# Encoder layer: layer norm, gated short convolution, windowed attention, output projection

A Trainium2 kernel in Tile, and a series of changes to it. Each change is traced through the code, then its result is given.

The prologue normalises and transposes `x` into `xT`, held as a high and a low float32r part, and 247 input steps, the first seven inside the prologue and steps 0 and 1 unsplit through `first_mm`, stream weight pieces through `load`, `split` and `mm` or `mm_pair`. Chunks 12 to 24 have 11 steps each: five plain pieces and six pairs, where `sums` builds weight sums on the vector engine and `mm_pair` does a Strassen-like product into `pacc` banks that `pair_sums` recombines. Finished chunks feed attention (pool `pa`), then the gated convolution (pool `pc`), and their results go to the DRAM tiles `yd`, all but the last convolution group's, come back through `y_load` and overwrite `xT`. A second loop of 64 steps multiplies by the output weights and applies the final layer norm. Work is issued pass by pass, with `at` deferring functions to later passes; tracked dependencies and slot counts order the engines.

## The reference

~~~python
import jax, jax.numpy as jnp
from jax import lax
import numpy as np
D_MODEL = 4096
BATCH = 1
SEQ = 256
DEPTH = 1
MIX_WIDTH = D_MODEL
CONV_WIDTH = MIX_WIDTH // 2
ATTN_WIDTH = MIX_WIDTH - CONV_WIDTH
HEAD_DIM = 128
N_Q_HEADS = ATTN_WIDTH // HEAD_DIM
N_KV_HEADS = max(1, N_Q_HEADS // 4)
GQA_GROUP = N_Q_HEADS // N_KV_HEADS
KV_WIDTH = N_KV_HEADS * HEAD_DIM
WINDOW = 128
BLOCK = 128
DN_ALPHA = (2.0 * DEPTH) ** 0.25
DN_BETA = (8.0 * DEPTH) ** -0.25
LN_EPS = 1e-5
NEG_INF = -1e30
OFF_CB = 0
OFF_CC = OFF_CB + CONV_WIDTH
OFF_CH = OFF_CC + CONV_WIDTH
OFF_CZ = OFF_CH + CONV_WIDTH
OFF_Q = OFF_CZ + CONV_WIDTH
OFF_K = OFF_Q + ATTN_WIDTH
OFF_V = OFF_K + KV_WIDTH
OFF_AZ = OFF_V + KV_WIDTH
PROJ_WIDTH = OFF_AZ + ATTN_WIDTH
kernel_name = "hybrid_shortconv_swa_deepnorm_encoder"
def layer_norm(x, g, b):
    xf = x.astype(jnp.float32)
    mu = jnp.mean(xf, axis=-1, keepdims=True)
    var = jnp.mean(jnp.square(xf - mu), axis=-1, keepdims=True)
    y = (xf - mu) * lax.rsqrt(var + LN_EPS) * g.astype(jnp.float32) + b.astype(jnp.float32)
    return y.astype(x.dtype)
def alibi_slopes(n_heads):
    h = jnp.arange(1, n_heads + 1, dtype=jnp.float32)
    return jnp.exp2(-8.0 * h / n_heads)
def centred_short_conv(u, w):
    up = jnp.pad(u, ((0, 0), (1, 1), (0, 0)))
    return up[:, :-2] * w[0] + up[:, 1:-1] * w[1] + up[:, 2:] * w[2]
def banded_window_attention(q, k, v, sink):
    b, s, _ = q.shape
    nb = s // BLOCK
    qb = q.reshape(b, nb, BLOCK, N_KV_HEADS, GQA_GROUP, HEAD_DIM).astype(jnp.float32)
    def band(t):
        t = t.reshape(b, nb, BLOCK, N_KV_HEADS, HEAD_DIM).astype(jnp.float32)
        tp = jnp.pad(t, ((0, 0), (1, 1), (0, 0), (0, 0), (0, 0)))
        return jnp.concatenate([tp[:, :-2], tp[:, 1:-1], tp[:, 2:]], axis=2)
    kb, vb = band(k), band(v)
    scores = jnp.einsum("bnqhgd,bnkhd->bnhgqk", qb, kb) * (HEAD_DIM ** -0.5)
    blk = jnp.arange(nb, dtype=jnp.int32)[:, None]
    q_pos = blk * BLOCK + jnp.arange(BLOCK, dtype=jnp.int32)[None, :]
    k_pos = (blk - 1) * BLOCK + jnp.arange(3 * BLOCK, dtype=jnp.int32)[None, :]
    dist = jnp.abs(q_pos[:, :, None] - k_pos[:, None, :])
    valid = (dist <= WINDOW) & (k_pos[:, None, :] >= 0) & (k_pos[:, None, :] < s)
    slopes = alibi_slopes(N_Q_HEADS).reshape(N_KV_HEADS, GQA_GROUP)
    bias = -slopes[None, None, :, :, None, None] * dist[None, :, None, None].astype(jnp.float32)
    scores = jnp.where(valid[None, :, None, None], scores + bias, NEG_INF)
    sink_l = sink.astype(jnp.float32).reshape(1, 1, N_KV_HEADS, GQA_GROUP, 1, 1)
    m = jnp.maximum(jnp.max(scores, axis=-1, keepdims=True), sink_l)
    p = jnp.exp(scores - m)
    denom = jnp.sum(p, axis=-1, keepdims=True) + jnp.exp(sink_l - m)
    out = jnp.einsum("bnhgqk,bnkhd->bnqhgd", p / denom, vb)
    return out.reshape(b, s, ATTN_WIDTH).astype(q.dtype)
def hybrid_layer(x, w_in, conv_w, sink, w_out, ln_g, ln_b):
    p = x @ w_in
    c_b = p[..., OFF_CB:OFF_CC]
    c_c = p[..., OFF_CC:OFF_CH]
    c_h = p[..., OFF_CH:OFF_CZ]
    c_z = p[..., OFF_CZ:OFF_Q]
    a_q = p[..., OFF_Q:OFF_K]
    a_k = p[..., OFF_K:OFF_V]
    a_v = p[..., OFF_V:OFF_AZ]
    a_z = p[..., OFF_AZ:PROJ_WIDTH]
    y_conv = c_b * centred_short_conv(c_c * c_h, conv_w) * jax.nn.silu(c_z)
    y_attn = banded_window_attention(a_q, a_k, a_v, sink) * jax.nn.silu(a_z)
    y = jnp.concatenate([y_conv, y_attn], axis=-1) @ w_out
    return layer_norm(DN_ALPHA * x + y, ln_g, ln_b)
def setup_inputs(seed: int = 0) -> dict:
    key = jax.random.key(seed)
    ks = jax.random.split(key, 10)
    x = jax.random.normal(ks[0], (BATCH, SEQ, D_MODEL), jnp.float32)
    emb_ln_g = 1.0 + 0.02 * jax.random.normal(ks[1], (D_MODEL,), jnp.float32)
    emb_ln_b = 0.02 * jax.random.normal(ks[2], (D_MODEL,), jnp.float32)
    col_scale = (jnp.ones((PROJ_WIDTH,), jnp.float32)
                 .at[OFF_CH:OFF_CZ].set(DN_BETA)
                 .at[OFF_V:OFF_AZ].set(DN_BETA))
    w_in = (jax.random.normal(ks[3], (DEPTH, D_MODEL, PROJ_WIDTH), jnp.float32)
            * (D_MODEL ** -0.5) * col_scale)
    conv_w = jax.random.normal(ks[4], (DEPTH, 3, CONV_WIDTH), jnp.float32) * (3.0 ** -0.5)
    sink = 0.5 * jax.random.normal(ks[5], (DEPTH, N_Q_HEADS), jnp.float32)
    w_out = (jax.random.normal(ks[6], (DEPTH, MIX_WIDTH, D_MODEL), jnp.float32)
             * (MIX_WIDTH ** -0.5) * DN_BETA)
    ln_g = 1.0 + 0.02 * jax.random.normal(ks[7], (DEPTH, D_MODEL), jnp.float32)
    ln_b = 0.02 * jax.random.normal(ks[8], (DEPTH, D_MODEL), jnp.float32)
    return {"x": x, "emb_ln_g": emb_ln_g, "emb_ln_b": emb_ln_b, "w_in": w_in,
            "conv_w": conv_w, "sink": sink, "w_out": w_out, "ln_g": ln_g, "ln_b": ln_b}
def reference(x, emb_ln_g, emb_ln_b, w_in, conv_w, sink, w_out, ln_g, ln_b):
    h = layer_norm(x, emb_ln_g, emb_ln_b)
    for l in range(DEPTH):
        h = hybrid_layer(h, w_in[l], conv_w[l], sink[l], w_out[l], ln_g[l], ln_b[l])
    return h
_drawn_inputs = setup_inputs
def setup_inputs(seed=0):
    import zlib
    import numpy as np
    out = dict(_drawn_inputs(seed))
    spreads = {}
    factors = {'emb_ln_g': 2.707, 'emb_ln_b': 2.752, 'sink': 64.0, 'ln_g': 7.968, 'ln_b': 7.991}
    for name, (base, spread) in spreads.items():
        noise = np.random.default_rng([zlib.crc32(name.encode()), seed]).standard_normal(out[name].shape)
        drawn = base * np.exp(spread * noise) if base else spread * noise
        out[name] = __import__('jax').numpy.asarray(drawn.astype(out[name].dtype))
    for name, factor in factors.items():
        out[name] = (out[name] * factor).astype(out[name].dtype)
    return out
~~~

## The kernel

This version passes the check below.

~~~python
import math
from contextlib import ExitStack
import concourse.bass as bass
import concourse.tile as tile
from concourse import mybir
from concourse._compat import with_exitstack
F32 = mybir.dt.float32
F32R = mybir.dt.float32r
AF = mybir.ActivationFunctionType
ALU = mybir.AluOpType
AX = mybir.AxisListType
P = 128
D = 4096
S = 256
KT = D // P
HEADS = 16
GROUP = 4
CONV_T = 16
WINDOW = 128
LN_EPS = 1e-5
ALPHA = 2.0 ** 0.25
NEG = -1e32
HK = KT // 2
PIECE = HK * P
CHUNKS = [512] * 7 + [256] * 2
Y_ORDER = list(range(16, 32)) + list(range(16))
C_CB, C_CC, C_CH, C_CZ, C_Q, C_K, C_V, C_AZ = 0, 4, 8, 12, 16, 20, 21, 22
NG = HEADS // GROUP
W = 512
PK = PIECE // W
NPC = KT // PK
IN_ORDER = [C_K, C_V]
for _g in range(NG):
    IN_ORDER += [C_AZ + _g, C_Q + _g]
for _c in range(NG):
    IN_ORDER += [C_CC + _c, C_CH + _c, C_CZ + _c, C_CB + _c]
NS = 6
HW = W // 2
HT = S // 2
S_FIRST = IN_ORDER.index(C_CZ)
S_LAST = len(IN_ORDER) - 2
S_UNITS = "s S s S S s S s S S s".split()
def units(ci):
    if not S_FIRST <= ci <= S_LAST:
        return [("in", ci, q) for q in range(NPC)]
    q, p, us = 2 * NS // PK, 0, []
    for u in S_UNITS:
        if u == "s":
            us.append(("in", ci, q))
            q += 1
        else:
            us.append(("pair", ci, p))
            p += 1
    assert q == NPC and p == NS
    return us
IN_STEPS = [u for ci in range(len(IN_ORDER)) for u in units(ci)]
IN_PIECES = [u[1:] for u in IN_STEPS if u[0] == "in"]
IN_PAIRS = [u[1:] for u in IN_STEPS if u[0] == "pair"]
N_IN = len(IN_STEPS)
@with_exitstack
def encoder_kernel(ctx: ExitStack, tc: tile.TileContext, x, emb_g, emb_b, wi, ws, conv_w, sink, wo, ln_g, ln_b, out):
    nc = tc.nc
    PSUM = bass.MemoryType.PSUM
    const = ctx.enter_context(tc.tile_pool(name="const", bufs=1))
    wpool = ctx.enter_context(tc.tile_pool(name="wpool", bufs=3))
    small = ctx.enter_context(tc.tile_pool(name="small", bufs=4))
    ps_acc = ctx.enter_context(tc.tile_pool(name="ps_acc", bufs=4, space=PSUM))
    pps = ExitStack()
    ps_att = pps.enter_context(tc.tile_pool(name="ps_att", bufs=4, space=PSUM))
    ps_p = None
    dram = ctx.enter_context(tc.tile_pool(name="dram", bufs=1, space=bass.MemoryType.DRAM))
    yd = [dram.tile([P, GROUP, S], F32, name=f"yd{q}") for q in range(NPC - 1)]
    ctx.enter_context(tc.manual_schedule())
    steps = list(IN_STEPS)
    chunks = []
    c0 = 0
    for w in CHUNKS:
        pk = PIECE // w
        chunks.append((c0, w, pk, len(steps)))
        for q in range(KT // pk):
            steps.append(("out", c0 * KT // PIECE, q))
        c0 += w
    raw, wh, wl = {}, {}, {}
    def load(j, to=None):
        if j >= len(steps):
            return
        kind, a, b = steps[j]
        if to is None:
            to = raw[j] = wpool.tile([P, PIECE], F32, name="wraw")
        if kind == "pair":
            nc.sync.dma_start(out=to[:, 0:4 * HW], in_=ws[IN_PAIRS.index((a, b))])
        else:
            nc.sync.dma_start(out=to, in_=wi[IN_PIECES.index((a, b))] if kind == "in" else wo[a + b])
    def sums(j):
        if j >= len(steps) or steps[j][0] != "pair":
            return
        r = raw[j].rearrange("p (b w) -> p b w", w=HW)
        nc.vector.tensor_tensor(r[:, 4:6, :], r[:, 1:3, :], r[:, 0:1, :].to_broadcast([P, 2, HW]), op=ALU.add)
        nc.vector.tensor_tensor(r[:, 6, :], r[:, 5, :], r[:, 1, :], op=ALU.add)
        nc.vector.tensor_tensor(r[:, 7, :], r[:, 6, :], r[:, 3, :], op=ALU.add)
    def part(j, t):
        return t[:, HW:] if steps[j][0] == "pair" else t
    def split_hi(j):
        over = j == len(steps) - 1
        wh[j] = wpool.tile([P, PIECE], F32R, name="whi", tag="wraw" if over else "whi")
        nc.scalar.activation(part(j, wh[j]), part(j, raw[j]), AF.Copy)
    def split_lo(j):
        over = j == len(steps) - 1
        wl[j] = wpool.tile([P, PIECE], F32R, name="wlo", tag="wraw" if over else "wlo")
        nc.vector.tensor_tensor(part(j, wl[j]), part(j, raw.pop(j)), part(j, wh[j]).bitcast(F32), op=ALU.subtract)
    def split(j):
        if j < len(steps):
            split_hi(j)
            split_lo(j)
    ident = const.tile([P, P], F32, name="ident")
    nc.gpsimd.memset(ident, 1.0)
    nc.gpsimd.affine_select(ident, ident, pattern=[[1, P]], base=0, channel_multiplier=-1,
                            compare_op=ALU.is_equal, fill=0.0)
    g_c = const.tile([P, KT], F32, name="g_c")
    b_c = const.tile([P, KT], F32, name="b_c")
    cw = const.tile([P, CONV_T, 3], F32, name="cw")
    sk = const.tile([P, HEADS], F32, name="sk")
    xT = const.tile([P, KT, 2 * S], F32R, name="xT")
    musd = const.tile([P, 2, 4], F32, name="musd")
    eps_t = const.tile([P, 1], F32, name="eps_t")
    nc.vector.memset(eps_t, LN_EPS)
    acc = {}
    def mm(j):
        _, ci, q = steps[j]
        hi, lo = wh.pop(j), wl.pop(j)
        first = j == 0 or steps[j - 1][1] != ci
        last = j == N_IN - 1 or steps[j + 1][1] != ci
        for k in range(PK):
            kt = q * PK + k
            for i in range(2):
                if first and k == 0:
                    acc[ci, i] = ps_acc.tile([P, W], F32, name="acc")
                a = acc[ci, i]
                xh, xl = xT[:, kt, i * P:(i + 1) * P], xT[:, kt, S + i * P:S + (i + 1) * P]
                hk, lk = hi[:, k * W:(k + 1) * W], lo[:, k * W:(k + 1) * W]
                nc.tensor.matmul(a, xh, hk, start=(first and k == 0), stop=False)
                nc.tensor.matmul(a, xh, lk, start=False, stop=False)
                nc.tensor.matmul(a, xl, hk, start=False, stop=(last and k == PK - 1))
    pacc, SC = {}, None
    def mm_pair(j):
        _, ci, p = steps[j]
        hi, lo = (t.pop(j).rearrange("p (b w) -> p b w", w=HW) for t in (wh, wl))
        if p == 0:
            for k in range(2):
                pacc[ci, k] = ps_p.tile([P, 2, HW], F32, name="pacc")
        a, b = 2 * p, 2 * p + 1
        x = lambda kt, i: (xT[:, kt, i * HT:(i + 1) * HT], xT[:, kt, S + i * HT:S + (i + 1) * HT])
        sc = lambda k: (SC[:, p, 0, k, :], SC[:, p, 1, k, :])
        p0, p1, c0, c1 = pacc[ci, 0], pacc[ci, 1], acc[ci, 0], acc[ci, 1]
        for (ah, al), w, o, opens, closes in (
                (x(a, 0), 2, p0[:, 0, :], True, False), (x(b, 0), 3, c0[:, 0:HW], False, False),
                (sc(3), 1, c0[:, HW:W], False, False), (x(b, 1), 7, c1[:, 0:HW], False, False),
                (sc(0), 5, p1[:, 1, :], True, False), (sc(1), 6, p0[:, 1, :], False, True),
                (sc(2), 4, p1[:, 0, :], False, True)):
            nc.tensor.matmul(o, ah, hi[:, w, :], start=(opens and p == 0), stop=False)
            nc.tensor.matmul(o, ah, lo[:, w, :], start=False, stop=False)
            nc.tensor.matmul(o, al, hi[:, w, :], start=False, stop=(closes and p == NS - 1))
    def small_chain(dst, w):
        sd = small.tile([P, w], F32, name="sd")
        nc.scalar.activation(sd, dst[:, :, 1], AF.Sqrt, bias=eps_t)
        v = small.tile([P, w], F32, name="v")
        nc.vector.tensor_scalar(v, dst[:, :, 1], LN_EPS, -0.5, op0=ALU.add, op1=ALU.mult)
        y0 = small.tile([P, w], F32, name="y0")
        nc.vector.reciprocal(y0, sd)
        t = small.tile([P, w], F32, name="t")
        nc.vector.tensor_tensor(t, y0, y0, op=ALU.mult)
        nc.vector.tensor_tensor(t, t, v, op=ALU.mult)
        nc.vector.scalar_tensor_tensor(dst[:, :, 2], t, 1.5, y0, op0=ALU.add, op1=ALU.mult)
        nc.vector.scalar_tensor_tensor(dst[:, :, 3], dst[:, :, 0], -1.0, dst[:, :, 2], op0=ALU.mult, op1=ALU.mult)
    with tc.tile_pool(name="pro", bufs=1) as pro:
        warm = small.tile([P, 1], F32, name="sd")
        nc.scalar.activation(warm, eps_t, AF.Sqrt)
        xs = [pro.tile([P, D], F32, name=f"x{i}") for i in range(2)]
        hT = pro.tile([P, KT, S], F32, name="hT")
        def x_load(i):
            for c0, c1 in ((0, 1024), (1024, 2048), (2048, 3072), (3072, 3584), (3584, 4096)):
                nc.sync.dma_start(out=xs[i][:, c0:c1], in_=x[i * P:(i + 1) * P, c0:c1])
        first = [wpool.tile([P, PIECE], F32, name=f"first{j}", tag="whi") for j in range(2)]
        x_load(0)
        nc.sync.dma_start(out=g_c, in_=emb_g)
        nc.sync.dma_start(out=b_c, in_=emb_b)
        load(0, first[0])
        load(1, first[1])
        x_load(1)
        for j in range(2, 4):
            load(j)
        nc.sync.dma_start(out=cw, in_=conv_w)
        nc.sync.dma_start(out=sk, in_=bass.AP(tensor=sink.tensor, offset=sink.offset, ap=[[0, P], [1, HEADS]]))
        load(4)
        NQ = KT // 4
        st = [pro.tile([P, NQ, 6], F32, name=f"st{i}") for i in range(2)]
        def stats(i, c):
            nc.vector.bn_stats(st[i][:, c, :], xs[i][:, c * 512:(c + 1) * 512])
        def stats_end(i):
            nc.vector.bn_aggr(musd[:, i, 0:2], st[i])
            small_chain(musd[:, i:i + 1, :], 1)
        def norm(i, q):
            sl = slice(q * 512, (q + 1) * 512)
            nc.vector.tensor_scalar(xs[i][:, sl], xs[i][:, sl], musd[:, i, 0:1], musd[:, i, 2:3],
                                    op0=ALU.subtract, op1=ALU.mult)
        def transp(i, q, pool, name):
            pt = pool.tile([P, 4, P], F32, name=name)
            for k in range(4):
                kt = q * 4 + k
                nc.tensor.transpose(pt[:, k, :], xs[i][:, kt * P:(kt + 1) * P], ident)
            return pt
        def turned1(i, q, pt):
            for k in range(4):
                kt = q * 4 + k
                nc.scalar.activation(hT[:, kt, i * P:(i + 1) * P], pt[:, k, :], AF.Identity, scale=g_c[:, kt:kt + 1],
                                     bias=b_c[:, kt:kt + 1])
        pair = {}
        def transp2(q, tiles=(0, 1)):
            for half in range(2):
                if tiles[0] == 0:
                    pair[q, half] = ps_att.tile([P, 2, S], F32, name="att")
                for k in range(2):
                    kt = q * 4 + half * 2 + k
                    for i in tiles:
                        nc.tensor.transpose(pair[q, half][:, k, i * P:(i + 1) * P], xs[i][:, kt * P:(kt + 1) * P],
                                            ident)
        def turned2(q):
            for half in range(2):
                pt = pair.pop((q, half))
                for k in range(2):
                    kt = q * 4 + half * 2 + k
                    nc.scalar.activation(hT[:, kt, :], pt[:, k, :], AF.Identity, scale=g_c[:, kt:kt + 1],
                                         bias=b_c[:, kt:kt + 1])
        for i in range(2):
            acc[0, i] = ps_acc.tile([P, W], F32, name="acc")
        def first_mm(q, i):
            for k in range(PK):
                kt = q * PK + k
                nc.tensor.matmul(acc[0, i], hT[:, kt, i * P:(i + 1) * P], first[q][:, k * W:(k + 1) * W],
                                 start=(kt == 0), stop=False)
        def x_split(q):
            sl = slice(q * 4, q * 4 + 4)
            nc.vector.tensor_copy(xT[:, sl, 0:S], hT[:, sl, :])
            nc.vector.tensor_tensor(xT[:, sl, S:2 * S], hT[:, sl, :], xT[:, sl, 0:S].bitcast(F32), op=ALU.subtract)
        for c in range(NQ):
            stats(0, c)
        stats_end(0)
        wu = ps_att.tile([P, 512], F32, name="att")
        for _ in range(2):
            nc.tensor.matmul(wu, ident, xs[0][:, 3072:3584], start=True, stop=True)
        t0 = []
        for q in range(2):
            norm(0, q)
            t0.append(transp(0, q, ps_att, "att"))
        for q in range(2):
            turned1(0, q, t0[q])
            first_mm(q, 0)
        for q in range(2, NQ):
            norm(0, q)
        for c in range(NQ):
            stats(1, c)
        transp2(2, (0,))
        transp2(3, (0,))
        stats_end(1)
        split_hi(2)
        for q in range(NQ):
            norm(1, q)
        t1 = [transp(1, q, ps_acc, "acc") for q in range(2)]
        transp2(2, (1,))
        turned1(1, 0, t1[0])
        first_mm(0, 1)
        transp2(3, (1,))
        turned1(1, 1, t1[1])
        first_mm(1, 1)
        turned2(2)
        split_lo(2)
        load(5)
        x_split(2)
        turned2(3)
        x_split(3)
        split(3)
        load(6)
        transp2(4)
        mm(2)
        turned2(4)
        x_split(4)
        split(4)
        load(7)
        transp2(5)
        mm(3)
        turned2(5)
        x_split(5)
        split(5)
        load(8)
        transp2(6)
        mm(4)
        turned2(6)
        x_split(6)
        split(6)
        load(9)
        transp2(7)
        mm(5)
        turned2(7)
        x_split(7)
        split(7)
        load(10)
        mm(6)
        split(8)
        load(11)
        x_split(0)
        split(9)
        load(12)
        x_split(1)
    n_pro = 7
    tab = const.tile([P, 2, S], F32, name="tab")
    ph = ExitStack()
    pa = ph.enter_context(tc.tile_pool(name="pa", bufs=1))
    def build_tab():
        ti = pa.tile([P, 2, S], F32, name="ti", tag="s")
        nc.gpsimd.iota(ti, pattern=[[-P, 2], [1, S]], base=0, channel_multiplier=-1,
                       allow_small_or_imprecise_dtypes=True)
        tf = pa.tile([P, 2, S], F32, name="tf", tag="p", bufs=3)
        nc.vector.tensor_scalar(tf, ti, -1.0, None, op0=ALU.mult)
        nc.vector.tensor_tensor(tf, tf, ti, op=ALU.max)
        nc.vector.tensor_scalar(ti, tf, float(WINDOW), NEG, op0=ALU.is_gt, op1=ALU.mult)
        nc.vector.tensor_tensor(tab, ti, tf, op=ALU.subtract)
    def token_tile(pool, name, ci, func, scale=1.0):
        t = pool.tile([P, 2, W], F32, name=name, tag="tm")
        for i in range(2):
            nc.scalar.activation(t[:, i, :], acc.pop((ci, i)), func, scale=scale)
        return t
    def turned(t):
        banks = []
        for b in range(2):
            ps = ps_att.tile([P, 2, S], F32, name="att")
            for c in range(2):
                for i in range(2):
                    nc.tensor.transpose(ps[:, c, i * P:(i + 1) * P], t[:, i, (2 * b + c) * P:(2 * b + c + 1) * P], ident)
            banks.append(ps)
        return banks
    def halves(hi, lo, src):
        nc.scalar.activation(hi, src, AF.Copy)
        nc.vector.tensor_tensor(lo, src, hi.bitcast(F32), op=ALU.subtract)
    st_ = {}
    kT = pa.tile([P, NG, 2, S], F32R, name="kT")
    v = pa.tile([P, 2, 2, W], F32R, name="v")
    def end_k(ci, g):
        st_["k"] = token_tile(pa, "k", ci, AF.Copy)
    def k_turn(g):
        for b, ps in enumerate(turned(st_.pop("k"))):
            halves(kT[:, 2 * b:2 * b + 2, 0, :], kT[:, 2 * b:2 * b + 2, 1, :], ps)
    def end_v(ci, g):
        for i in range(2):
            halves(v[:, i, 0, :], v[:, i, 1, :], acc.pop((ci, i)))
    def end_z(ci, g):
        st_["z"] = token_tile(pa, "z", ci, AF.Silu)
    def z_turn(g):
        zT = st_["zT"] = pa.tile([P, GROUP, S], F32, name="zT")
        for b, ps in enumerate(turned(st_.pop("z"))):
            nc.scalar.activation(zT[:, 2 * b:2 * b + 2, :], ps, AF.Copy)
    def end_q(ci, g):
        st_["q"] = token_tile(pa, "q", ci, AF.Copy, P ** -0.5)
    def q_turn(g):
        for b, ps in enumerate(turned(st_.pop("q"))):
            q = st_["q", b] = pa.tile([P, 2, 2, S], F32R, name="qhl", bufs=2)
            halves(q[:, 0, :, :], q[:, 1, :, :], ps)
    def scores(h):
        g, a = h // GROUP, h % 2
        q = st_["q", h % GROUP // 2]
        s_ps = ps_att.tile([P, 2, S], F32, name="att")
        for b in range(2):
            o = s_ps[:, b, :]
            qh, ql = q[:, 0, a, b * P:(b + 1) * P], q[:, 1, a, b * P:(b + 1) * P]
            nc.tensor.matmul(o, qh, kT[:, g, 0, :], start=True, stop=False)
            nc.tensor.matmul(o, qh, kT[:, g, 1, :], start=False, stop=False)
            nc.tensor.matmul(o, ql, kT[:, g, 0, :], start=False, stop=True)
        slope = 2.0 ** (-8.0 * (h + 1) / HEADS)
        s = pa.tile([P, 2, S], F32, name="s")
        nc.vector.scalar_tensor_tensor(s, tab, slope, s_ps, op0=ALU.mult, op1=ALU.add)
        m = small.tile([P, 2], F32, name="m")
        nc.vector.tensor_reduce(m, s, axis=AX.X, op=ALU.max)
        nm = small.tile([P, 2], F32, name="nm")
        nc.vector.tensor_scalar(nm, m, sk[:, h:h + 1], -1.0, op0=ALU.max, op1=ALU.mult)
        p = pa.tile([P, 2, S], F32, name="p", bufs=3)
        den = small.tile([P, 2], F32, name="den")
        es = small.tile([P, 2], F32, name="es")
        for b in range(2):
            nc.scalar.activation(p[:, b, :], s[:, b, :], AF.Exp, bias=nm[:, b:b + 1], accum_out=den[:, b:b + 1])
        nc.scalar.activation(es, nm, AF.Exp, bias=sk[:, h:h + 1])
        nc.vector.tensor_tensor(den, den, es, op=ALU.add)
        rd = small.tile([P, 2], F32, name="rd")
        nc.vector.reciprocal(rd, den)
        for b in range(2):
            nc.vector.tensor_scalar(p[:, b, :], p[:, b, :], rd[:, b:b + 1], None, op0=ALU.mult)
        st_["p", h] = p
    def p_tr(h):
        p = st_.pop(("p", h))
        t_ps = ps_att.tile([P, 2, S], F32, name="att")
        for kb in range(2):
            for b in range(2):
                nc.tensor.transpose(t_ps[:, kb, b * P:(b + 1) * P], p[:, b, kb * P:(kb + 1) * P], ident)
        t = st_["pT", h] = pa.tile([P, 2, 2, S], F32R, name="pT", bufs=2)
        halves(t[:, 0, :, :], t[:, 1, :, :], t_ps)
    def pv(h):
        t, g = st_.pop(("pT", h)), h // GROUP
        o_ps = ps_att.tile([P, S], F32, name="att")
        for kb in range(2):
            vh, vl = v[:, kb, 0, g * P:(g + 1) * P], v[:, kb, 1, g * P:(g + 1) * P]
            nc.tensor.matmul(o_ps, vh, t[:, 0, kb, :], start=(kb == 0), stop=False)
            nc.tensor.matmul(o_ps, vh, t[:, 1, kb, :], start=False, stop=False)
            nc.tensor.matmul(o_ps, vl, t[:, 0, kb, :], start=False, stop=(kb == 1))
        if h % GROUP == 0:
            st_["ya"] = pa.tile([P, GROUP, S], F32, name="ya")
        nc.vector.tensor_tensor(st_["ya"][:, h % GROUP, :], o_ps, st_["zT"][:, h % GROUP, :], op=ALU.mult)
        if h % GROUP == GROUP - 1:
            nc.sync.dma_start(out=yd[g], in_=st_["ya"])
    pc = None
    def open_pc():
        nonlocal pc, SC, ps_att, ps_p
        ph.close()
        pc = ph.enter_context(tc.tile_pool(name="pc", bufs=1))
        SC = pc.tile([P, NS, 2, 4, HT], F32R, name="SC")
        pps.close()
        ps_att = pps.enter_context(tc.tile_pool(name="ps_att2", bufs=2, space=PSUM))
        ps_p = pps.enter_context(tc.tile_pool(name="ps_p", bufs=2, space=PSUM))
    def x_sums(q):
        sl = slice(4 * q, 4 * q + 4)
        xf = pc.tile([P, 2, 2, S], F32, name="xf", tag="ug")
        nc.vector.tensor_tensor(xf.rearrange("p r k t -> p (r k) t"), xT[:, sl, 0:S].bitcast(F32),
                                xT[:, sl, S:2 * S].bitcast(F32), op=ALU.add)
        a11, a12, a21, a22 = (xf[:, :, k, i * HT:(i + 1) * HT] for i in range(2) for k in range(2))
        s = pc.tile([P, 2, 4, HT], F32, name="s", tag="t")
        for k, o0, o1, op in ((0, a21, a22, ALU.subtract), (1, s[:, :, 0, :], a11, ALU.subtract),
                              (2, a11, a21, ALU.subtract), (3, a12, s[:, :, 1, :], ALU.add)):
            nc.vector.tensor_tensor(s[:, :, k, :], o0, o1, op=op)
        for r in range(2):
            halves(SC[:, 2 * q + r, 0, :, :], SC[:, 2 * q + r, 1, :, :], s[:, r, :, :])
    def pair_sums(ci):
        e = st_["e", ci] = pc.tile([P, 2, 2, HW], F32, name="e")
        u2 = pc.tile([P, HW], F32, name="u2")
        p0, p1 = (pacc.pop((ci, k)) for k in range(2))
        nc.scalar.activation(e[:, 0, 0, :], p0[:, 0, :], AF.Copy)
        nc.vector.tensor_tensor(u2, e[:, 0, 0, :], p0[:, 1, :], op=ALU.add)
        nc.vector.tensor_tensor(e[:, 1, 0, :], u2, p1[:, 0, :], op=ALU.add)
        nc.vector.tensor_tensor(e[:, 0, 1, :], p1[:, 1, :], u2, op=ALU.subtract)
        nc.vector.tensor_tensor(e[:, 1, 1, :], p1[:, 1, :], e[:, 1, 0, :], op=ALU.subtract)
    def whole(t, ci):
        e = st_.pop(("e", ci))
        for i in range(2):
            nc.vector.tensor_tensor(t[:, i, :], acc.pop((ci, i)), e[:, i, :, :].rearrange("p b w -> p (b w)"),
                                    op=ALU.add)
    def conv_tile(name, ci, func):
        if ("e", ci) not in st_:
            return token_tile(pc, name, ci, func)
        t = pc.tile([P, 2, W], F32, name=name, tag="tm")
        whole(t, ci)
        if func is not AF.Copy:
            nc.scalar.activation(t, t, func)
        return t
    def product(name, ci, t):
        u = pc.tile([P, 2, W], F32, name=name, tag="ug")
        if ("e", ci) in st_:
            whole(u, ci)
            nc.vector.tensor_tensor(u, u, t, op=ALU.mult)
        else:
            for i in range(2):
                nc.vector.tensor_tensor(u[:, i, :], acc.pop((ci, i)), t[:, i, :], op=ALU.mult)
        return u
    def end_cc(ci, c):
        st_["c"] = conv_tile("cc", ci, AF.Copy)
    def end_ch(ci, c):
        st_["u"] = product("u", ci, st_["c"])
    def conv(c):
        t = st_["t"] = pc.tile([P, 4, S], F32, name="t")
        for b, ps in enumerate(turned(st_.pop("u"))):
            for a in range(2):
                k, d, u = 4 * c + 2 * b + a, t[:, 2 * b + a, :], ps[:, a, :]
                nc.scalar.activation(d, u, AF.Identity, scale=cw[:, k, 1:2])
                nc.vector.scalar_tensor_tensor(d[:, 1:S], u[:, 0:S - 1], cw[:, k, 0:1], d[:, 1:S],
                                               op0=ALU.mult, op1=ALU.add)
                nc.vector.scalar_tensor_tensor(d[:, 0:S - 1], u[:, 1:S], cw[:, k, 2:3], d[:, 0:S - 1],
                                               op0=ALU.mult, op1=ALU.add)
    def end_cz(ci, c):
        st_["s"] = conv_tile("sz", ci, AF.Silu)
    def end_cb(ci, c):
        st_["g"] = product("g", ci, st_["s"])
    def gate(c):
        y = st_["yc"] = pc.tile([P, 4, S], F32, name="yc")
        for b, ps in enumerate(turned(st_.pop("g"))):
            nc.vector.tensor_tensor(y[:, 2 * b:2 * b + 2, :], ps, st_["t"][:, 2 * b:2 * b + 2, :], op=ALU.mult)
        if c < NG - 1:
            nc.sync.dma_start(out=yd[NG + c], in_=y)
    def y_load(q):
        t = st_["y", q] = pc.tile([P, GROUP, S], F32, name="yl", bufs=2)
        nc.sync.dma_start(out=t, in_=yd[q])
    def y_split(q):
        y = st_.pop(("y", q)) if q < NPC - 1 else st_.pop("yc")
        d = xT[:, 4 * q:4 * q + 4, :]
        halves(d[:, :, 0:S], d[:, :, S:2 * S], y)
    build_tab()
    later = {}
    def at(j, fn, *a):
        later.setdefault(j, []).append((fn, a))
    ENDS = [(C_AZ, end_z), (C_V, end_v), (C_K, end_k), (C_Q, end_q), (C_CZ, end_cz), (C_CH, end_ch), (C_CC, end_cc),
            (C_CB, end_cb)]
    def chunk_end(j, ci):
        c0, fn = next((c, f) for c, f in ENDS if IN_ORDER[ci] >= c)
        g = IN_ORDER[ci] - c0
        fn(ci, g)
        turn = {end_z: z_turn, end_k: k_turn, end_q: q_turn, end_ch: conv, end_cb: gate}.get(fn)
        if turn:
            at(j + 1, turn, g)
        if fn is end_q:
            h = g * GROUP
            for t, f, a in ((2, scores, 0), (2, scores, 1), (3, scores, 2), (4, p_tr, 0), (4, p_tr, 1), (4, scores, 3),
                            (5, pv, 0), (5, p_tr, 2), (6, pv, 1), (6, p_tr, 3), (7, pv, 2), (8, pv, 3)):
                at(j + t, f, h + a)
    c_ch0 = IN_ORDER.index(C_CH)
    for j in range(n_pro, N_IN):
        kind, ci, q = steps[j]
        mm_pair(j) if kind == "pair" else mm(j)
        for fn, a in later.pop(j, []):
            fn(*a)
        if ci == len(IN_ORDER) - 1:
            if q < NPC - 1:
                y_load(q)
            if q:
                y_split(q - 1)
        if kind == "pair" and q == NS - 1:
            at(j + 1, pair_sums, ci)
        if ci == c_ch0 and q in (1, 3, 5):
            x_sums(q // 2)
        if steps[j + 1][1] != ci or j == N_IN - 1:
            if ci == c_ch0 - 1:
                open_pc()
            if S_FIRST <= ci <= S_LAST:
                at(j + 1, chunk_end, j + 1, ci)
            else:
                chunk_end(j, ci)
        load(j + 6)
        sums(j + 4)
        split(j + 3)
    ncs = len(chunks)
    res = {}
    p2 = R = st2 = ms2 = rows = t5 = lhs5 = None
    def bcast(src, a, n):
        return bass.AP(tensor=src.tensor, offset=src.offset + a, ap=[[0, P], [1, n]])
    emb_gr, emb_br = ctx_rows["g"], ctx_rows["b"]
    def open_p2():
        nonlocal p2, R, st2, ms2, rows, t5, lhs5, ps_att
        ph.close()
        pps.close()
        ps_att = ctx.enter_context(tc.tile_pool(name="ps_att3", bufs=4, space=PSUM))
        p2 = ctx.enter_context(tc.tile_pool(name="p2", bufs=1))
        R = p2.tile([P, 2, D], F32, name="R")
        st2 = [p2.tile([P, ncs, 6], F32, name=f"s2{i}") for i in range(2)]
        ms2 = p2.tile([P, 2, 4], F32, name="ms2")
        rows = p2.tile([P, D], F32R, name="rows")
        t5 = p2.tile([P, 2, P], F32, name="t5")
        nc.vector.memset(t5, 0.0)
        nc.vector.memset(t5[:, :, 3:5], 1.0)
        lhs5 = p2.tile([P, 2, P], F32R, name="lhs5")
    def build_rows():
        for src, slots_h, slot_l in ((ln_g, (0, 1), 2), (ln_b, (3,), 4)):
            w = p2.tile([KT, P], F32, name="lnw")
            nc.sync.dma_start(out=w, in_=src.rearrange("(a b) -> a b", b=P))
            hl = p2.tile([KT, 2, P], F32R, name="lnhl")
            nc.vector.tensor_copy(hl[:, 0, :], w)
            nc.vector.tensor_tensor(hl[:, 1, :], w, hl[:, 0, :].bitcast(F32), op=ALU.subtract)
            for r in slots_h:
                nc.sync.dma_start(out=rows[r:r + 1, :].bitcast(F32), in_=hl[:, 0, :].bitcast(F32))
            nc.sync.dma_start(out=rows[slot_l:slot_l + 1, :].bitcast(F32), in_=hl[:, 1, :].bitcast(F32))
    def res_load(n):
        if n >= ncs:
            return
        c0, w, _, _ = chunks[n]
        t = "z" if n == ncs - 1 else ""
        gb = p2.tile([P, 3, w], F32, name="gb" + t)
        xc = p2.tile([P, 2, w], F32, name="xc" + t)
        nc.sync.dma_start(out=gb[:, 0, :], in_=bcast(emb_gr, c0, w))
        nc.sync.dma_start(out=gb[:, 1, :], in_=bcast(emb_br, c0, w))
        nc.sync.dma_start(out=gb[:, 2, :], in_=bcast(ln_g, c0, w))
        for i in range(2):
            nc.sync.dma_start(out=xc[:, i, :], in_=x[i * P:(i + 1) * P, c0:c0 + w])
        res[n] = gb, xc
    def residual(n):
        gb, xc = res[n]
        for i in range(2):
            nc.vector.tensor_scalar(xc[:, i, :], xc[:, i, :], musd[:, i, 0:1], musd[:, i, 2:3],
                                    op0=ALU.subtract, op1=ALU.mult)
            nc.vector.tensor_tensor(xc[:, i, :], xc[:, i, :], gb[:, 0, :], op=ALU.mult)
            nc.vector.tensor_tensor(xc[:, i, :], xc[:, i, :], gb[:, 1, :], op=ALU.add)
    oacc = {}
    def mm_out(j, n, halves, k0=0, k1=None):
        c0, w, pk, j0 = chunks[n]
        hi, lo = wh[j], wl[j]
        for k in range(k0, k1 or pk):
            s = (j - j0) * pk + k
            for i in halves:
                if s == 0:
                    oacc[n, i] = ps_acc.tile([P, 512], F32, name="acc")[:, 0:w]
                o = oacc[n, i]
                yh, yl = xT[:, s, i * P:(i + 1) * P], xT[:, s, S + i * P:S + (i + 1) * P]
                hk, lk = hi[:, k * w:(k + 1) * w], lo[:, k * w:(k + 1) * w]
                nc.tensor.matmul(o, yh, hk, start=(s == 0), stop=False)
                nc.tensor.matmul(o, yh, lk, start=False, stop=False)
                nc.tensor.matmul(o, yl, hk, start=False, stop=(s == KT - 1))
    def end_out(n, i):
        c0, w, _, _ = chunks[n]
        r = R[:, i, c0:c0 + w]
        nc.vector.scalar_tensor_tensor(r, res[n][1][:, i, :], ALPHA, oacc.pop((n, i)), op0=ALU.mult, op1=ALU.add)
        nc.vector.bn_stats(st2[i][:, n, :], r)
        return r
    def end_out2(n, i, r):
        nc.vector.tensor_tensor(r, r, res[n][0][:, 2, :], op=ALU.mult)
    def finish_lhs(n, i):
        r = end_out(n, i)
        nc.vector.bn_aggr(ms2[:, i, 0:2], st2[i])
        small_chain(ms2[:, i:i + 1, :], 1)
        ch = small.tile([P, 1], F32R, name="ch")
        c = ms2[:, i, 3:4]
        nc.vector.tensor_copy(ch, c)
        nc.vector.tensor_tensor(t5[:, i, 1:2], c, ch.bitcast(F32), op=ALU.subtract)
        nc.vector.tensor_copy(t5[:, i, 0:3:2], ch.bitcast(F32).to_broadcast([P, 2]))
        end_out2(n, i, r)
    def finish_tr(i):
        tp = ps_att.tile([P, P], F32, name="att")
        nc.tensor.transpose(tp, t5[:, i, :], ident)
        nc.scalar.activation(lhs5[0:5, i, :], tp[0:5, :], AF.Copy)
    def finish_out(i, cs):
        for c in cs:
            sl = slice(c * 512, (c + 1) * 512)
            sh = ps_att.tile([P, 512], F32, name="att")
            nc.tensor.matmul(sh, lhs5[0:5, i, :], rows[0:5, sl], start=True, stop=True)
            nc.vector.scalar_tensor_tensor(R[:, i, sl], R[:, i, sl], ms2[:, i, 2:3], sh, op0=ALU.mult, op1=ALU.add)
            if c % 2 == 1 and c < 7 or c >= 6:
                s0 = c if c >= 6 else c - 1
                sl = slice(s0 * 512, (c + 1) * 512)
                (nc.sync if c % 4 == 1 or c == 6 else nc.scalar).dma_start(out=out[i * P:(i + 1) * P, sl], in_=R[:, i, sl])
    for n, (c0, w, pk, j0) in enumerate(chunks):
        npc = KT // pk
        for q in range(npc):
            j = j0 + q
            mm_out(j, n, (0,) if n == ncs - 1 else (0, 1))
            for fn, a in later.pop(j, []):
                fn(*a)
            if j == N_IN:
                y_split(NPC - 1)
            if j == N_IN + 1:
                open_p2()
                res_load(0)
            load(j + 6)
            if j + 3 < len(steps) - 1:
                split(j + 3)
            if j + 4 == len(steps) - 1:
                split(j + 4)
            if q == (0 if n == ncs - 1 else 5 if n == 0 else min(2, npc - 1)):
                residual(n)
            if n == 1 and q == 4:
                build_rows()
                nc.scalar.activation(small.tile([P, 1], F32, name="sd"), eps_t, AF.Sqrt)
            if n == ncs - 3 and q == 4:
                res_load(ncs - 1)
        if n < ncs - 1:
            for i in range(2):
                end_out2(n, i, end_out(n, i))
            if n + 1 < ncs - 1:
                res_load(n + 1)
    last_mm = chunks[-1][3]
    n = ncs - 1
    finish_lhs(n, 0)
    mm_out(last_mm, n, (1,))
    mm_out(last_mm + 1, n, (1,))
    finish_tr(0)
    mm_out(last_mm + 2, n, (1,), 0, 2)
    finish_out(0, range(0, 4))
    mm_out(last_mm + 2, n, (1,), 2, 8)
    mm_out(last_mm + 3, n, (1,), 0, 1)
    finish_out(0, range(4, 8))
    mm_out(last_mm + 3, n, (1,), 1, 8)
    finish_lhs(n, 1)
    finish_tr(1)
    finish_out(1, range(8))
ctx_rows = {}
_OUTS = [((S, D), 'float32')]
def kernel(**inputs):
    import numpy as _np
    import concourse.bacc as _bacc
    import concourse.tile as _tile
    from concourse import mybir as _mybir
    from concourse.bass_utils import run_bass_kernel_spmd as _run
    a = {k: _np.asarray(v) for k, v in inputs.items()}
    col = lambda v: _np.ascontiguousarray(v.reshape(KT, P).T)
    w_in = a["w_in"].reshape(KT, P, len(IN_ORDER), W)[:, :, IN_ORDER]
    wi = _np.stack([w_in[q * PK:(q + 1) * PK, :, ci].transpose(1, 0, 2).reshape(P, PIECE) for ci, q in IN_PIECES])
    ws = _np.stack([_np.stack([w_in[2 * p + k, :, ci, h * HW:(h + 1) * HW] for k, h in ((0, 1), (1, 1), (0, 0), (1, 0))],
                              axis=1).reshape(P, 4 * HW) for ci, p in IN_PAIRS])
    wo4 = a["w_out"].reshape(KT, P, D)[Y_ORDER].transpose(1, 0, 2)
    cuts = _np.cumsum([0] + CHUNKS)
    wo = _np.concatenate([wo4[:, :, c0:c1].reshape(P, -1) for c0, c1 in zip(cuts[:-1], cuts[1:])], axis=1)
    wo = _np.ascontiguousarray(wo.reshape(P, -1, PIECE).transpose(1, 0, 2))
    arrays = {
        "x": _np.ascontiguousarray(a["x"].reshape(S, D)),
        "emb_g": col(a["emb_ln_g"]),
        "emb_b": col(a["emb_ln_b"]),
        "wi": wi,
        "ws": ws,
        "conv_w": _np.ascontiguousarray(a["conv_w"].reshape(3, CONV_T, P).transpose(2, 1, 0)),
        "sink": _np.ascontiguousarray(a["sink"].reshape(HEADS)),
        "wo": wo,
        "ln_g": _np.ascontiguousarray(a["ln_g"].reshape(D)),
        "ln_b": _np.ascontiguousarray(a["ln_b"].reshape(D)),
        "emb_g_row": _np.ascontiguousarray(a["emb_ln_g"].reshape(D)),
        "emb_b_row": _np.ascontiguousarray(a["emb_ln_b"].reshape(D)),
    }
    nc = _bacc.Bacc("TRN2", target_bir_lowering=False, num_devices=1)
    ap = {}
    for k, v in arrays.items():
        ap[k] = nc.dram_tensor(f"in_{k}", v.shape, _mybir.dt.from_np(v.dtype), kind="ExternalInput").ap()
    o = nc.dram_tensor("out_0", (S, D), _mybir.dt.float32, kind="ExternalOutput").ap()
    ctx_rows["g"], ctx_rows["b"] = ap["emb_g_row"], ap["emb_b_row"]
    with _tile.TileContext(nc) as tc:
        encoder_kernel(tc, ap["x"], ap["emb_g"], ap["emb_b"], ap["wi"], ap["ws"], ap["conv_w"], ap["sink"], ap["wo"],
                       ap["ln_g"], ap["ln_b"], o)
    r = _run(nc, [{f"in_{k}": v for k, v in arrays.items()}], core_ids=[0])
    return r.results[0]["out_0"].reshape(1, S, D)
~~~

## The check

Each version is built for the chip and then run in the instruction-level simulator with its race detector on. The run must end, and the outputs must be finite and agree with the reference within bounds. A version can fail by a data race (a PSUM bank conflict among them), a semaphore race, a deadlock, NaN or inf, wrong values, a read of memory that it has not written, or a refusal by the build. The simulator fills memory that was never written with NaN and refuses most reads of bytes that still belong to an earlier tile. Tile gives a tile its slot at its first write; tiles of one tag take their slots in the order in which the code first writes them, while other ready work may be reordered; a deadlock over slots is found when the kernel is built.

## Change 1, to the kernel above

~~~diff
--- before.py
+++ after.py
@@ -85,11 +85,12 @@
         if j >= len(steps):
             return
         kind, a, b = steps[j]
-        if to is None:
-            to = raw[j] = wpool.tile([P, PIECE], F32, name="wraw")
         if kind == "pair":
+            to = raw[j] = pc.tile([P, PIECE], F32, name="praw", bufs=3)
             nc.sync.dma_start(out=to[:, 0:4 * HW], in_=ws[IN_PAIRS.index((a, b))])
         else:
+            if to is None:
+                to = raw[j] = wpool.tile([P, PIECE], F32, name="wraw")
             nc.sync.dma_start(out=to, in_=wi[IN_PIECES.index((a, b))] if kind == "in" else wo[a + b])
     def sums(j):
         if j >= len(steps) or steps[j][0] != "pair":
@@ -437,12 +438,12 @@
             halves(SC[:, 2 * q + r, 0, :, :], SC[:, 2 * q + r, 1, :, :], s[:, r, :, :])
     def pair_sums(ci):
         e = st_["e", ci] = pc.tile([P, 2, 2, HW], F32, name="e")
-        u2 = pc.tile([P, HW], F32, name="u2")
         p0, p1 = (pacc.pop((ci, k)) for k in range(2))
         nc.scalar.activation(e[:, 0, 0, :], p0[:, 0, :], AF.Copy)
-        nc.vector.tensor_tensor(u2, e[:, 0, 0, :], p0[:, 1, :], op=ALU.add)
-        nc.vector.tensor_tensor(e[:, 1, 0, :], u2, p1[:, 0, :], op=ALU.add)
-        nc.vector.tensor_tensor(e[:, 0, 1, :], p1[:, 1, :], u2, op=ALU.subtract)
+        u = e[:, 1, 0, :]
+        nc.vector.tensor_tensor(u, e[:, 0, 0, :], p0[:, 1, :], op=ALU.add)
+        nc.vector.tensor_tensor(e[:, 0, 1, :], p1[:, 1, :], u, op=ALU.subtract)
+        nc.vector.tensor_tensor(u, u, p1[:, 0, :], op=ALU.add)
         nc.vector.tensor_tensor(e[:, 1, 1, :], p1[:, 1, :], e[:, 1, 0, :], op=ALU.subtract)
     def whole(t, ci):
         e = st_.pop(("e", ci))
@@ -485,13 +486,13 @@
     def end_cb(ci, c):
         st_["g"] = product("g", ci, st_["s"])
     def gate(c):
-        y = st_["yc"] = pc.tile([P, 4, S], F32, name="yc")
+        y = st_["yc"] = st_["t"]
         for b, ps in enumerate(turned(st_.pop("g"))):
-            nc.vector.tensor_tensor(y[:, 2 * b:2 * b + 2, :], ps, st_["t"][:, 2 * b:2 * b + 2, :], op=ALU.mult)
+            nc.vector.tensor_tensor(y[:, 2 * b:2 * b + 2, :], ps, y[:, 2 * b:2 * b + 2, :], op=ALU.mult)
         if c < NG - 1:
             nc.sync.dma_start(out=yd[NG + c], in_=y)
     def y_load(q):
-        t = st_["y", q] = pc.tile([P, GROUP, S], F32, name="yl", bufs=2)
+        t = st_["y", q] = pc.tile([P, GROUP, S], F32, name="yl", tag="praw", bufs=3)
         nc.sync.dma_start(out=t, in_=yd[q])
     def y_split(q):
         y = st_.pop(("y", q)) if q < NPC - 1 else st_.pop("yc")
@@ -509,13 +510,14 @@
         fn(ci, g)
         turn = {end_z: z_turn, end_k: k_turn, end_q: q_turn, end_ch: conv, end_cb: gate}.get(fn)
         if turn:
-            at(j + 1, turn, g)
+            at(j + 1 + (S_FIRST <= ci <= S_LAST), turn, g)
         if fn is end_q:
             h = g * GROUP
             for t, f, a in ((2, scores, 0), (2, scores, 1), (3, scores, 2), (4, p_tr, 0), (4, p_tr, 1), (4, scores, 3),
                             (5, pv, 0), (5, p_tr, 2), (6, pv, 1), (6, p_tr, 3), (7, pv, 2), (8, pv, 3)):
                 at(j + t, f, h + a)
     c_ch0 = IN_ORDER.index(C_CH)
+    nxt = n_pro + 6
     for j in range(n_pro, N_IN):
         kind, ci, q = steps[j]
         mm_pair(j) if kind == "pair" else mm(j)
@@ -537,7 +539,9 @@
                 at(j + 1, chunk_end, j + 1, ci)
             else:
                 chunk_end(j, ci)
-        load(j + 6)
+        while nxt <= j + (7 if S_FIRST <= steps[min(nxt, N_IN - 1)][1] <= S_LAST else 6):
+            load(nxt)
+            nxt += 1
         sums(j + 4)
         split(j + 3)
     ncs = len(chunks)
~~~

The change moves pair loads into a three-slot `praw` tag of `pc` that `y_load` shares, drops `u2`, gates in place in `st_["t"]`, delays some turns and loads up to seven steps ahead. Two things are to be checked: whether each `praw` slot is free of its earlier reader without a cycle of waits, and whether `st_["t"]` still holds the convolution result until `gate` and `y_split` use it.

A paired chunk has 11 steps with pairs at offsets 1, 3, 4, 6, 8 and 9, so the third pair before any pair lies at least 5 steps back. `load` for pair j is issued in pass j-7; the `split` of that earlier holder, the last reader of its `praw` slot, in pass j-8 or sooner. The last pair, step 237, is split in pass 234 and `y_load(0)` comes in 239; `y_load(3)` in 242 follows `y_split(0)` in 240. Every `praw` wait points back to issued work, so no circle forms. With its tags `pc` takes 64 KB per partition of the about 67.7 KB that `wpool`, `const` and `small` leave. `open_pc` in pass 87 precedes the first pair load in 90.

Tag `t` last holds `s` in pass 93. `conv(0)` writes in 96, and each `gate(c)` comes after the `C_CB` chunk of its group. Only `conv(c + 1)`, 22 passes after `gate(c)`, takes a new tile, and it waits for the `yd[NG + c]` store. `gate(3)` and then `y_split(NPC - 1)` run in pass 247; `open_p2` closes `pc` in 248. The result survives to both uses.

Verdict: it passes the check.

Result: the version passed the check.

## Change 2, on top of change 1

~~~diff
--- before.py
+++ after.py
@@ -331,14 +331,13 @@
             nc.scalar.activation(t[:, i, :], acc.pop((ci, i)), func, scale=scale)
         return t
     def turned(t):
-        banks = []
-        for b in range(2):
-            ps = ps_att.tile([P, 2, S], F32, name="att")
-            for c in range(2):
-                for i in range(2):
-                    nc.tensor.transpose(ps[:, c, i * P:(i + 1) * P], t[:, i, (2 * b + c) * P:(2 * b + c + 1) * P], ident)
-            banks.append(ps)
-        return banks
+        return [turned_bank(t, b) for b in range(2)]
+    def turned_bank(t, b):
+        ps = ps_att.tile([P, 2, S], F32, name="att")
+        for c in range(2):
+            for i in range(2):
+                nc.tensor.transpose(ps[:, c, i * P:(i + 1) * P], t[:, i, (2 * b + c) * P:(2 * b + c + 1) * P], ident)
+        return ps
     def halves(hi, lo, src):
         nc.scalar.activation(hi, src, AF.Copy)
         nc.vector.tensor_tensor(lo, src, hi.bitcast(F32), op=ALU.subtract)
@@ -430,7 +429,7 @@
         nc.vector.tensor_tensor(xf.rearrange("p r k t -> p (r k) t"), xT[:, sl, 0:S].bitcast(F32),
                                 xT[:, sl, S:2 * S].bitcast(F32), op=ALU.add)
         a11, a12, a21, a22 = (xf[:, :, k, i * HT:(i + 1) * HT] for i in range(2) for k in range(2))
-        s = pc.tile([P, 2, 4, HT], F32, name="s", tag="t")
+        s = pc.tile([P, 2, 4, HT], F32, name="s", tag="e")
         for k, o0, o1, op in ((0, a21, a22, ALU.subtract), (1, s[:, :, 0, :], a11, ALU.subtract),
                               (2, a11, a21, ALU.subtract), (3, a12, s[:, :, 1, :], ALU.add)):
             nc.vector.tensor_tensor(s[:, :, k, :], o0, o1, op=op)
@@ -458,46 +457,57 @@
         if func is not AF.Copy:
             nc.scalar.activation(t, t, func)
         return t
-    def product(name, ci, t):
+    def factor(name, ci):
         u = pc.tile([P, 2, W], F32, name=name, tag="ug")
         if ("e", ci) in st_:
             whole(u, ci)
-            nc.vector.tensor_tensor(u, u, t, op=ALU.mult)
         else:
             for i in range(2):
-                nc.vector.tensor_tensor(u[:, i, :], acc.pop((ci, i)), t[:, i, :], op=ALU.mult)
+                nc.scalar.activation(u[:, i, :], acc.pop((ci, i)), AF.Copy)
         return u
+    def product(key, other):
+        u = st_[key]
+        nc.vector.tensor_tensor(u, u, st_[other], op=ALU.mult)
     def end_cc(ci, c):
         st_["c"] = conv_tile("cc", ci, AF.Copy)
     def end_ch(ci, c):
-        st_["u"] = product("u", ci, st_["c"])
-    def conv(c):
-        t = st_["t"] = pc.tile([P, 4, S], F32, name="t")
-        for b, ps in enumerate(turned(st_.pop("u"))):
-            for a in range(2):
-                k, d, u = 4 * c + 2 * b + a, t[:, 2 * b + a, :], ps[:, a, :]
-                nc.scalar.activation(d, u, AF.Identity, scale=cw[:, k, 1:2])
-                nc.vector.scalar_tensor_tensor(d[:, 1:S], u[:, 0:S - 1], cw[:, k, 0:1], d[:, 1:S],
-                                               op0=ALU.mult, op1=ALU.add)
-                nc.vector.scalar_tensor_tensor(d[:, 0:S - 1], u[:, 1:S], cw[:, k, 2:3], d[:, 0:S - 1],
-                                               op0=ALU.mult, op1=ALU.add)
+        st_["u"] = factor("u", ci)
+    def conv_tr(c, b):
+        if b == 0:
+            st_["t"] = [pc.tile([P, 2, S], F32, name=f"t{k}") for k in range(2)]
+        ps = st_["ps", b] = turned_bank(st_["u"], b)
+        for a in range(2):
+            k = 4 * c + 2 * b + a
+            nc.scalar.activation(st_["t"][b][:, a, :], ps[:, a, :], AF.Identity, scale=cw[:, k, 1:2])
+    def conv_mul(c, b):
+        ps = st_.pop(("ps", b))
+        for a in range(2):
+            k, d, u = 4 * c + 2 * b + a, st_["t"][b][:, a, :], ps[:, a, :]
+            nc.vector.scalar_tensor_tensor(d[:, 1:S], u[:, 0:S - 1], cw[:, k, 0:1], d[:, 1:S],
+                                           op0=ALU.mult, op1=ALU.add)
+            nc.vector.scalar_tensor_tensor(d[:, 0:S - 1], u[:, 1:S], cw[:, k, 2:3], d[:, 0:S - 1],
+                                           op0=ALU.mult, op1=ALU.add)
     def end_cz(ci, c):
         st_["s"] = conv_tile("sz", ci, AF.Silu)
     def end_cb(ci, c):
-        st_["g"] = product("g", ci, st_["s"])
-    def gate(c):
-        y = st_["yc"] = st_["t"]
-        for b, ps in enumerate(turned(st_.pop("g"))):
-            nc.vector.tensor_tensor(y[:, 2 * b:2 * b + 2, :], ps, y[:, 2 * b:2 * b + 2, :], op=ALU.mult)
+        st_["g"] = factor("g", ci)
+    def gate_tr(c, b):
+        st_["ps", b] = turned_bank(st_["g"], b)
+    def gate_mul(c, b):
+        y = st_["t"][b]
+        nc.vector.tensor_tensor(y, st_.pop(("ps", b)), y, op=ALU.mult)
         if c < NG - 1:
-            nc.sync.dma_start(out=yd[NG + c], in_=y)
+            nc.sync.dma_start(out=yd[NG + c][:, 2 * b:2 * b + 2, :], in_=y)
     def y_load(q):
         t = st_["y", q] = pc.tile([P, GROUP, S], F32, name="yl", tag="praw", bufs=3)
         nc.sync.dma_start(out=t, in_=yd[q])
     def y_split(q):
-        y = st_.pop(("y", q)) if q < NPC - 1 else st_.pop("yc")
         d = xT[:, 4 * q:4 * q + 4, :]
-        halves(d[:, :, 0:S], d[:, :, S:2 * S], y)
+        if q < NPC - 1:
+            halves(d[:, :, 0:S], d[:, :, S:2 * S], st_.pop(("y", q)))
+        else:
+            for b in range(2):
+                halves(d[:, 2 * b:2 * b + 2, 0:S], d[:, 2 * b:2 * b + 2, S:2 * S], st_["t"][b])
     build_tab()
     later = {}
     def at(j, fn, *a):
@@ -508,9 +518,20 @@
         c0, fn = next((c, f) for c, f in ENDS if IN_ORDER[ci] >= c)
         g = IN_ORDER[ci] - c0
         fn(ci, g)
-        turn = {end_z: z_turn, end_k: k_turn, end_q: q_turn, end_ch: conv, end_cb: gate}.get(fn)
+        turn = {end_z: z_turn, end_k: k_turn, end_q: q_turn}.get(fn)
         if turn:
-            at(j + 1 + (S_FIRST <= ci <= S_LAST), turn, g)
+            at(j + 1, turn, g)
+        if fn in (end_ch, end_cb):
+            key, other, tr, mul = ("u", "c", conv_tr, conv_mul) if fn is end_ch else ("g", "s", gate_tr, gate_mul)
+            if ci < len(IN_ORDER) - 1:
+                at(j + 2, product, key, other)
+                for t, f, b in ((4, tr, 0), (5, tr, 1), (5, mul, 0), (7, mul, 1)):
+                    at(j + t, f, g, b)
+            else:
+                product(key, other)
+                for f in (tr, mul):
+                    for b in range(2):
+                        at(j + 1, f, g, b)
         if fn is end_q:
             h = g * GROUP
             for t, f, a in ((2, scores, 0), (2, scores, 1), (3, scores, 2), (4, p_tr, 0), (4, p_tr, 1), (4, scores, 3),
@@ -537,6 +558,8 @@
                 open_pc()
             if S_FIRST <= ci <= S_LAST:
                 at(j + 1, chunk_end, j + 1, ci)
+            elif ci == c_ch0:
+                chunk_end(j + 1, ci)
             else:
                 chunk_end(j, ci)
         while nxt <= j + (7 if S_FIRST <= steps[min(nxt, N_IN - 1)][1] <= S_LAST else 6):
~~~

The change splits the convolution and gate work into `factor`, `product`, transposes and multiplies at separate steps, halves `t` into two tiles, and moves the `s` of `x_sums` to tag `e`. Two things are to be checked: whether the banks kept in `st_["ps", b]` fit the two `att` slots until their last reads, and whether tags `ug`, `tm`, `e`, `t0` and `t1` are rewritten only after their readers.

For a `C_CH` or `C_CB` chunk before the last, `chunk_end` called with J places `product` at J+2, bank 0's transposes at J+4, bank 1's at J+5, and the multiplies at J+5 and J+7. At most two `att` banks are open, and the next `gate_tr` or `conv_tr` comes after both are popped. In pass 247 two `gate_tr` calls fill two free banks before the two `gate_mul` calls. Two slots suffice.

`ug` holds `xf` until pass 93, `u` from 95 to its transposes at 101, `g` from 118 to 123, and the next `u` from 140. `tm` is read by `product` at J+2 and rewritten at J+11. `s` leaves `e` in pass 93, `pair_sums` first writes it in 106, and `whole` reads each `e` one pass after its write. `t0` and `t1`, written from 100 and 101, are multiplied and stored at 123 and 125 and replaced at 144 and 145. `y_split` reads the last pair in 247, after `gate_mul`. Each rewrite follows its readers and waits for them.

Verdict: it passes the check.

Result: the version passed the check.

## Change 3, on top of change 2

~~~diff
--- before.py
+++ after.py
@@ -463,7 +463,7 @@
             whole(u, ci)
         else:
             for i in range(2):
-                nc.scalar.activation(u[:, i, :], acc.pop((ci, i)), AF.Copy)
+                nc.vector.tensor_copy(u[:, i, :], acc.pop((ci, i)))
         return u
     def product(key, other):
         u = st_[key]
~~~

The change makes `factor` evacuate the accumulators of unpaired chunks with `nc.vector.tensor_copy` in place of a scalar-engine copy. Two things are to be checked: whether the copy's place in the vector queue leaves no cycle between the `ug` slot, `acc` and the work queued behind it, and whether `u` holds the finished accumulator values before `product` multiplies them.

`tensor_copy` runs for the unpaired chunks 11 and 25, in passes 95 and 246. The `ug` slot was last used by `xf` in pass 93, and before the second copy by a `u` whose transposes are in 232 and 233. The copies wait for `mm(95)` and `mm(246)`, whose operands come from `split(95)` in pass 92 and `split(246)` in 243, ahead in the strictly ordered vector queue. Behind the copies stand `sums` and `split_lo` of later steps, which those matmuls do not use. Chunk 12 opens on chunk 10's banks, emptied in pass 87. No circle arises.

`mm` issues its 24 matmuls before `chunk_end` in the same pass, and the final `k` is the last write to each `acc` bank; the copy, as a reader of that bank, waits for it. `product` for chunk 11 comes in pass 98. For chunk 25 it comes at once, with a tracked dependency from the write of `u` to its read. Each copy has one PSUM input and an fp32 SBUF output, so `u` holds the complete sums.

Verdict: it passes the check.

Result: the version passed the check.

## Change 4, on top of change 2

~~~diff
--- before.py
+++ after.py
@@ -429,7 +429,7 @@
         nc.vector.tensor_tensor(xf.rearrange("p r k t -> p (r k) t"), xT[:, sl, 0:S].bitcast(F32),
                                 xT[:, sl, S:2 * S].bitcast(F32), op=ALU.add)
         a11, a12, a21, a22 = (xf[:, :, k, i * HT:(i + 1) * HT] for i in range(2) for k in range(2))
-        s = pc.tile([P, 2, 4, HT], F32, name="s", tag="e")
+        s = pc.tile([P, 2, 4, HT], F32, name="s", tag="t")
         for k, o0, o1, op in ((0, a21, a22, ALU.subtract), (1, s[:, :, 0, :], a11, ALU.subtract),
                               (2, a11, a21, ALU.subtract), (3, a12, s[:, :, 1, :], ALU.add)):
             nc.vector.tensor_tensor(s[:, :, k, :], o0, o1, op=op)
~~~

The change gives the `s` tile of `x_sums` the tag `t` in place of the tag `e`. Two things are to be checked: whether `pc` still fits in SBUF when `t` is a tag beside `t0`, `t1` and `e`, and whether `s` keeps its contents until both `halves` calls in `x_sums` have read it.

Per partition `pc` holds `SC` at 24 KB, three `praw` slots of 8 KB, `ug`, `tm` and `e` at 4 KB each, and `t0` and `t1` at 2 KB each: 64 KB. `conv_tr` names its tiles `t0` and `t1`, so no other tile uses tag `t`, and `s`, 1024 floats, opens a new 4 KB slot. The pool needs 68 KB. Also open are `wpool` (3 tags × 3 × 8 KB = 72 KB), `const` (`xT` 64, `tab` 2, the rest 1.06 KB) and `small` (ten names × 4 slots × 32 bytes = 1.25 KB), together 140.3 KB. The Trainium skill, "SBUF — State Buffer", gives about 208 KiB usable on trn2, so about 67.7 KB remain. 68 KB does not fit.

The contents of `s` would be safe: `x_sums` runs in passes 89, 91 and 93, and each new `s` waits for the two `halves` calls that read the last one. That does not help, because `pc` cannot be placed and the build stops there.

Verdict: the build refuses it.

Result: the version was refused by the build.

~~~text
ValueError: Not enough space for pool "pc" with 68 kb per partition, max_allocated=0 in MemoryType.SB. There was 67.53125 kb per partition left
  Pool allocated at kernel.py:421
  line 750, in kernel: encoder_kernel(tc, ap["x"], ap["emb_g"], ap["emb_b"], ap["wi"], ap["ws"], ap["conv_w"], ap["sink"], ap["wo"],
~~~

## Change 5, to the kernel above

~~~diff
--- before.py
+++ after.py
@@ -440,7 +440,7 @@
         u2 = pc.tile([P, HW], F32, name="u2")
         p0, p1 = (pacc.pop((ci, k)) for k in range(2))
         nc.scalar.activation(e[:, 0, 0, :], p0[:, 0, :], AF.Copy)
-        nc.vector.tensor_tensor(u2, e[:, 0, 0, :], p0[:, 1, :], op=ALU.add)
+        nc.vector.tensor_tensor(u2, p0[:, 0, :], p0[:, 1, :], op=ALU.add)
         nc.vector.tensor_tensor(e[:, 1, 0, :], u2, p1[:, 0, :], op=ALU.add)
         nc.vector.tensor_tensor(e[:, 0, 1, :], p1[:, 1, :], u2, op=ALU.subtract)
         nc.vector.tensor_tensor(e[:, 1, 1, :], p1[:, 1, :], e[:, 1, 0, :], op=ALU.subtract)
~~~

The change makes the `u2` addition in `pair_sums` read `p0[:, 0, :]` directly in place of its copy in `e[:, 0, 0, :]`. Two things are to be checked: whether both halves of `p0` are final when `u2` is computed, and whether one vector `tensor_tensor` can take both of its tensor inputs from PSUM and receive their true values.

For chunk 12 the last pair is step 105. `mm_pair` there writes `p0[:, 0, :]` with its first product and `p0[:, 1, :]` with `sc(1)` and block 6. `at(j + 1, pair_sums, ci)` puts `pair_sums` in pass 106, after those matmuls, and its reads depend on them. Both halves of `p0` are final.

`p0` comes from `ps_p`, opened with `space=PSUM`; its tile of 2 × 256 floats is one 2 KiB bank. The `u2` line now has `p0[:, 0, :]` as first tensor and `p0[:, 1, :]` as second, so both tensor inputs of one vector instruction lie in PSUM. The Trainium skill, "PSUM — Partial Sum Buffer", allows a VectorE instruction at most one tensor input from PSUM; given two, trn2 reads the second as zeros without an error. `u2` would then miss `p0[:, 1, :]`, and so would three quarters of `e`. The other vector lines of `pair_sums` each pair one PSUM block with an SBUF tile. The build meets this illegal operand pair at the first `pair_sums`, on the `u2` line, and stops.

Verdict: the build refuses it.

Result: the version was refused by the build.

~~~text
AssertionError: tensor_tensor: in0 and in1 cannot both be in PSUM; an instruction reads at most one non-scalar input from PSUM (copy one to SBUF first)
  line 723, in kernel: encoder_kernel(tc, ap["x"], ap["emb_g"], ap["emb_b"], ap["wi"], ap["ws"], ap["conv_w"], ap["sink"], ap["wo"],
  line 523, in encoder_kernel: fn(*a)
  line 443, in pair_sums: nc.vector.tensor_tensor(u2, p0[:, 0, :], p0[:, 1, :], op=ALU.add)
~~~

## Change 6, on top of change 1

~~~diff
--- before.py
+++ after.py
@@ -492,7 +492,7 @@
         if c < NG - 1:
             nc.sync.dma_start(out=yd[NG + c], in_=y)
     def y_load(q):
-        t = st_["y", q] = pc.tile([P, GROUP, S], F32, name="yl", tag="praw", bufs=3)
+        t = st_["y", q] = pc.tile([P, GROUP, S], F32, name="yl", bufs=2)
         nc.sync.dma_start(out=t, in_=yd[q])
     def y_split(q):
         y = st_.pop(("y", q)) if q < NPC - 1 else st_.pop("yc")
~~~

The change gives the `yl` tiles of `y_load` their own tag with two slots, in place of sharing the three `praw` slots with the pair loads. Two things are to be checked: whether two slots suffice for the order in which `y_load` and `y_split` alternate, and whether `pc` fits in SBUF with `yl` and `praw` both present.

`y_load(q)` is issued in pass 239+q and `y_split(q - 1)` after it in the same pass. With two slots tile q takes the slot of tile q-2, whose `y_split(q - 2)` was issued in pass 238+q. The reader is always issued before the load that needs its slot, so two slots suffice for the alternation.

Per partition `pc` holds `SC` at 24 KB, `ug`, `t`, `e` and `tm` at 4 KB each, and three `praw` slots of 2048 floats, 24 KB, for the pair loads: 64 KB. A separate `yl` tag of two tiles of 1024 floats adds 8 KB, because a tag keeps its slots for the life of the pool whether or not pairs are still loading: 72 KB. Open beside it are `wpool` with 72 KB, `const` with 67.06 KB, mostly `xT`, and `small` with 1.25 KB, together 140.3 KB. The Trainium skill, "SBUF — State Buffer", gives about 208 KiB usable on trn2, which leaves about 67.7 KB. `pc` exceeds that by over 4 KB and cannot be placed.

Verdict: the build refuses it.

Result: the version was refused by the build.

~~~text
ValueError: Not enough space for pool "pc" with 72 kb per partition, max_allocated=0 in MemoryType.SB. There was 67.53125 kb per partition left
  Pool allocated at kernel.py:422
  line 727, in kernel: encoder_kernel(tc, ap["x"], ap["emb_g"], ap["emb_b"], ap["wi"], ap["ws"], ap["conv_w"], ap["sink"], ap["wo"],
~~~

## Change 7, on top of change 2

~~~diff
--- before.py
+++ after.py
@@ -85,12 +85,11 @@
         if j >= len(steps):
             return
         kind, a, b = steps[j]
+        if to is None:
+            to = raw[j] = wpool.tile([P, PIECE], F32, name="wraw")
         if kind == "pair":
-            to = raw[j] = pc.tile([P, PIECE], F32, name="praw", bufs=3)
             nc.sync.dma_start(out=to[:, 0:4 * HW], in_=ws[IN_PAIRS.index((a, b))])
         else:
-            if to is None:
-                to = raw[j] = wpool.tile([P, PIECE], F32, name="wraw")
             nc.sync.dma_start(out=to, in_=wi[IN_PIECES.index((a, b))] if kind == "in" else wo[a + b])
     def sums(j):
         if j >= len(steps) or steps[j][0] != "pair":
~~~

The change puts pair loads back into the `wraw` tag of `wpool`, so that `praw` serves only `y_load`, and keeps the load loop and the split convolution steps as they are. Two things are to be checked: whether DMAs queued on `nc.sync` behind a load waiting for `wraw` can still be reached, and whether each `wraw` slot is rewritten only after `split_hi` and `split_lo` have read it.

In the paired region pass j issues `load(j + 7)`, whose `wraw` slot step j+4 holds until `split(j + 4)` in pass j+1. In pass 122 this is `load(129)`, waiting for `split(126)` in pass 123; behind it on `nc.sync` stands the first `gate_mul` store. `split(126)` needs its DMA from pass 119, ahead of both, and the slots that step 123's matmuls release. It does not need the store, and `t0` is rewritten only in pass 144. `y_load(0)` in pass 239 stands behind `load(244)`, which waits for `split(241)` in pass 238, while `y_split(0)` comes in 240. Every queued DMA is reached.

`split_hi` reads `raw[j]` on the scalar engine, `split_lo` reads and pops it on the vector engine, and for a pair `sums` is issued one pass before both. The three slots go round in step order, so step j+7 inherits from step j+4. Its DMA is the new tile's first write and waits until all accessors of the old tile are done, so no slot is overwritten early.

Verdict: it passes the check.

Result: the version passed the check.
